# A change to a kernel

A Trainium2 kernel in raw Bass. Each change is traced through the code before it is run; then its result is given, and at the end why.

## The inputs

From the reference program:

~~~python
D_MODEL = 1024
BATCH = 1
SEQ = 2048
DEPTH = 1
DEC_BATCH = 8
DEC_SEQ = 8
PAST_LEN = 8192
PAGE_SIZE = 128
N_HEADS = 8
N_KV_HEADS = 2
HEAD_DIM = 64
GQA_GROUP = N_HEADS // N_KV_HEADS
N_IDX_HEADS = 8
D_IDX = 64
TOPK_MAX = 256
HGRN_HEADS = 4
HGRN_DK = 128
HGRN_DV = 128
HGRN_CHUNK = 64
NUM_BUCKETS = 32
MAX_EXACT = 16
MAX_DISTANCE = 128
ATTN_WIDTH = N_HEADS * HEAD_DIM
HGRN_WIDTH = HGRN_HEADS * HGRN_DV
MIX_WIDTH = ATTN_WIDTH + HGRN_WIDTH
D_FF = 4 * D_MODEL
QUERY_BLOCK = 128
EPS = 1e-6
kernel_name = "hymba_dsa_hgrn2_sandwich_step"
_drawn_inputs = setup_inputs
def setup_inputs(seed: int = 0) -> dict:
    key = jax.random.key(seed)
    ks = jax.random.split(key, 24)
    n_pages = PAST_LEN // PAGE_SIZE
    used = DEC_BATCH * n_pages
    n_phys = used + max(1, used // 4)
    proj = sum(_split_sizes())
    def nrm(k, shape, scale=1.0):
        return jax.random.normal(k, shape, dtype=jnp.float32) * scale
    def gain(k, shape):
        return 1.0 + nrm(k, shape, 0.02)
    page_table = jax.random.permutation(ks[0], n_phys)[:used].reshape(DEC_BATCH, n_pages).astype(jnp.int32)
    return {
        "x_prompt": nrm(ks[1], (BATCH, SEQ, D_MODEL)),
        "x_sample": nrm(ks[2], (DEC_BATCH, DEC_SEQ, D_MODEL)),
        "cache_k": nrm(ks[3], (DEPTH, n_phys, PAGE_SIZE, N_KV_HEADS, HEAD_DIM)),
        "cache_v": nrm(ks[4], (DEPTH, n_phys, PAGE_SIZE, N_KV_HEADS, HEAD_DIM)),
        "cache_idx_k": nrm(ks[5], (DEPTH, n_phys, PAGE_SIZE, D_IDX)),
        "state_hgrn": nrm(ks[6], (DEPTH, DEC_BATCH, HGRN_HEADS, HGRN_DK, HGRN_DV), 0.5),
        "page_table": page_table,
        "rel_bias": nrm(ks[7], (NUM_BUCKETS, N_HEADS), 0.5),
        "hgrn_lb_logits": nrm(ks[8], (DEPTH + 1, HGRN_HEADS * HGRN_DK)),
        "norm_pre_mix": gain(ks[9], (DEPTH, D_MODEL)),
        "norm_post_mix": gain(ks[10], (DEPTH, D_MODEL)),
        "norm_pre_mlp": gain(ks[11], (DEPTH, D_MODEL)),
        "norm_post_mlp": gain(ks[12], (DEPTH, D_MODEL)),
        "w_in": nrm(ks[13], (DEPTH, D_MODEL, proj), D_MODEL ** -0.5),
        "w_out": nrm(ks[14], (DEPTH, MIX_WIDTH, D_MODEL), MIX_WIDTH ** -0.5),
        "hgrn_out_norm": gain(ks[15], (DEPTH, HGRN_WIDTH)),
        "w_up": nrm(ks[16], (DEPTH, D_MODEL, D_FF), D_MODEL ** -0.5),
        "w_down": nrm(ks[17], (DEPTH, D_FF, D_MODEL), D_FF ** -0.5),
    }
def setup_inputs(seed=0):
    import zlib
    import numpy as np
    out = dict(_drawn_inputs(seed))
    spreads = {}
    factors = {'norm_post_mix': 10.737,
     'norm_pre_mlp': 37.81,
     'norm_post_mlp': 61.421,
     'hgrn_out_norm': 10.901,
     'rel_bias': 3.639,
     'cache_k': 3.232}
    for name, (base, spread) in spreads.items():
        noise = np.random.default_rng([zlib.crc32(name.encode()), seed]).standard_normal(out[name].shape)
        drawn = base * np.exp(spread * noise) if base else spread * noise
        out[name] = __import__('jax').numpy.asarray(drawn.astype(out[name].dtype))
    for name, factor in factors.items():
        out[name] = (out[name] * factor).astype(out[name].dtype)
    return out
~~~

## The kernel

This version passes the check below. Parts that the changes do not touch are left out, as marked.

~~~python
import math
from contextlib import ExitStack
import numpy as np
import concourse.bass as bass
from concourse import mybir
F32 = mybir.dt.float32
F32R = mybir.dt.float32r
BF16 = mybir.dt.bfloat16
I32 = mybir.dt.int32
ALU = mybir.AluOpType
ACT = mybir.ActivationFunctionType
AX = mybir.AxisListType
D = 1024
T = 2048
NS, TS = 8, 8
TA = T + NS * TS
P = 128
KD = D // P
HEADS, KVH, DH = 8, 2, 64
GROUP = HEADS // KVH
IH, DI = 8, 64
RH, DK = 4, 128
# ... lines 23 to 28 left out
C_Q, C_K, C_V, C_QI, C_KI, C_WI, C_RQ, C_RF, C_RI, C_RG, PROJ = np.cumsum(
# ... lines 30 to 33 left out
SKEW = 3 * P
LEVELS = 7
LEAST_K = 1e-37
ST = 512
NST = T // ST
class Chain:
    def __init__(self, eng, sem, base=0):
        self.eng, self.sem, self.base, self.n = eng, sem, base, 0
# ... lines 42 to 45 left out
def memory(nc, ctx):
    def sb(name, shape, dt=F32):
        return ctx.enter_context(nc.sbuf_tensor(name, shape, dt))
    def ps(name, shape, dt=F32):
        return ctx.enter_context(nc.psum_tensor(name, shape, dt))
    def sem(name):
        return nc.alloc_semaphore(name)
    return sb, ps, sem
# ... lines 54 to 60 stand in the diff
    SR = NS * TS
    KINDS = ("kv", "rg", "rf", "q", "rq", "qi", "ri")
    BY_ROWS = ("kv", "rg", "ri")
    NK = len(KINDS)
    PER = 4 * NK
    ALL = PER * NST
    END = NST - 1
    with ExitStack() as ctx:
        sb, ps, sem = memory(nc, ctx)
# ... lines 70 to 72 left out
        aT, aT_s = sb("hT", [P, 2, 2, KD, ST], F32R), sb("hT_sample", [P, KD, 2, SR], F32R)
# ... lines 74 to 80 stand in the diff
        qst = sb("q_stage", [P, 4, ST])
# ... lines 82 to 86 left out
        kst, bst = sb("k_stage", [P, 2, ST]), sb("b_stage", [P, 2, ST])
        gst, exg = sb("g_stage", [P, 4, ST]), sb("exp_neg_g", [P, 4, ST])
# ... lines 89 to 96 left out
        ident_in, gain_in, const_rdy, fold_in = sem("a_ident"), sem("a_gain"), sem("a_const"), sem("a_fold")
        w_in = [sem(f"a_w{b}") for b in range(RAW)]
        x0_in = [sem(f"a_x0{t}") for t in range(4)]
        hi_rdy, lo_rdy, w_used, u_done = sem("a_whi"), sem("a_wlo"), sem("a_wused"), sem("a_u")
        x_rdy, xs_in = sem("a_x_rdy"), sem("a_xs")
        sq_done, rs_done, rs_in = sem("a_sq"), sem("a_rs"), sem("a_rsin")
        h_rdy, turned, h_hi, h_lo = sem("a_h"), sem("a_hTps"), sem("a_hThi"), sem("a_hTlo")
        sq_s, rs_s, rs_s_in, hs_rdy, turned_s, hs_hi, hs_lo = (sem(f"a_s_{n}") for n in ("sq", "rs", "rsin", "h", "ps", "hi", "lo"))
        kv_rdy, g_mul, exf_done, q_rdy, rq_rdy, qi_rdy, v_rdy = (sem(f"a_{n}") for n in ("kv", "gmul", "exf", "q", "rq", "qi", "v"))
# ... lines 106 to 111 stand in the diff
        chain, lb_exp, one_rdy = sem("a_chain"), sem("a_lbexp"), sem("a_one")
# ... lines 113 to 136 left out
        with nc.Block() as block:
            @block.sync
            def _(sp):
# ... lines 140 to 156 left out
                def out(dst, src, done):
                    sp.dma_start(dst, src).then_inc(done, 16)
# ... lines 159 to 163 left out
                def store(i, p):
                    tok = slice(i * ST, (i + 1) * ST)
# ... lines 166 to 177 left out
                    if 12 <= p < 20:
                        c = (p - 12) // 2
                        if p % 2 == 0:
                            sp.wait_ge(k_rdy, 4 * i + c + 1)
                            out(sc["rkT"][c, :, tok], kst[:, c % 2, :], k_out[c % 2])
# ... lines 183 to 188 stand in the diff
                            out(sc["qT" if p == 15 else "qiT"][c, :, tok], qst[:, c, :], q_out[c])
# ... lines 190 to 196 left out
                def store_sample(p):
                    own = slice(T, TA)
# ... lines 199 to 233 left out
                for e in range(ALL + 3):
# ... lines 235 to 237 left out
                    if e >= 3:
                        store(*divmod(e - 3, PER))
                        if (e - 3) // PER == END:
                            store_sample((e - 3) % PER)
# ... lines 242 to 248 stand in the diff
                    sp.wait_ge(b_out[b], 32 * NST)
# ... lines 250 to 252 left out
            def _(pool):
                pool.dma_start(xs[:, :], io["x_sample"].rearrange("b t (o d) -> (b t) o d", o=1)[:, 0, :]).then_inc(xs_in, 16)
                for i in range(1, NST):
                    pool.wait_ge(turned, KD * i)
# ... lines 257 to 262 stand in the diff
                def hi(g):
# ... lines 264 to 282 left out
                def turned_high(i, k, b):
                    act.wait_ge(turned, KD * i + k + 1)
                    act.activation(aT[:, i % 2, 0, k, :], acc[:, b, :], ACT.Copy, scale=gain[:, k:k + 1]).then_inc(h_hi, 1)
                def leave(i, kind, n):
# ... lines 287 to 294 stand in the diff
                            act.wait_ge(r_rdy, 4 * i - 3 + n)
# ... lines 296 to 313 left out
                def sample(p):
# ... lines 315 to 344 left out
                        act.activation(flat(qist_s[:, :, :]), turned_rows("qi"), ACT.Copy, scale=0.125).then_inc(qi_s_rdy, 1)
# ... lines 346 to 352 stand in the diff
                hi(1)
# ... lines 354 to 356 left out
                for i in range(NST):
                    for p in range(PER):
# ... lines 359 to 366 left out
                        if 12 <= p < 20 and p % 2:
                            c = (p - 13) // 2
                            act.wait_ge(f_rdy, 4 * i + c + 1)
                            act.wait_ge(k_out[c % 2], 16 * (2 * i + c // 2))
# ... lines 371 to 376 stand in the diff
                        if (i, p) == (0, 0):
# ... lines 378 to 399 left out
            def _(dve):
# ... lines 401 to 458 left out
                def decay(i, c):
# ... lines 460 to 465 stand in the diff
                    one_over(e)
# ... lines 467 to 471 left out
                def sample(p):
# ... lines 473 to 478 left out
                        dve.tensor_tensor(gst_s, acc[0:SR, bank_s("rg"), :], ghb[0:SR, :], ALU.mult).then_inc(g_mul_s, 1)
# ... lines 480 to 497 left out
                    if p == 25:
                        dve.wait_ge(g_mul_s, 1)
# ... lines 500 to 505 stand in the diff
# ... lines 506 to 566 left out
            def _(pe):
# ... lines 568 to 614 left out
                for i in range(NST):
                    h = aT[:, i % 2, :, :, :]
                    for p in range(PER):
# ... lines 618 to 668 left out
                        if i < END and p >= 19 and p < 27:
# ... lines 670 to 677 left out
# ... lines 678 to 697 stand in the diff
# ... lines 698 to 701 left out
        AT = sb("pair_weights", [P, 2, RH, P])
        S = sb("state", [P, RH, P])
        mx = sb("mix_rows", [P, 2, RH, P])
        junk = sb("squares", [P, P])
# ... lines 706 to 717 stand in the diff
        ms_rdy, rs_done, mix_rdy, done = sem("r_ms"), sem("r_rs"), sem("r_mixr"), sem("r_done")
# ... lines 719 to 727 stand in the diff
            for par in range(2):
                body(NCH - 2 + par, NCH // 2 - 1, par)
# ... lines 730 to 736 stand in the diff
# ... lines 737 to 739 left out
        with nc.Block() as block:
            @block.sync
            def _(sp):
                def turned(dst, src, g, par, done):
                    sp.dma_start(dst[:, par, :, :], sc[src][:, :, bass.ds(g * P, P)].rearrange("h p t -> p h t")).then_inc(done[par], 16)
# ... lines 745 to 750 stand in the diff
                    sp.dma_start(vt[:, par, :, :].rearrange("p h v -> p (h v)"),
                                 sc["ri"][bass.ds(g * P, P), :]).then_inc(qv_in[par], 16)
                def load_gate(g, par):
                    sp.dma_start(gt[:, par, :, :].rearrange("p h v -> p (h v)"),
                                 sc["rg"][bass.ds(g * P, P), :]).then_inc(gate_rdy[par], 16)
                def store(g, par):
                    sp.wait_ge(done, g + 1)
# ... lines 758 to 774 stand in the diff
                            sp.dma_start(ahead[dst].ap(), io[n]).then_inc(x_ld, 16)
                        sp.wait_ge(x_zero, 2)
# ... lines 777 to 812 left out
                sp.dma_start(io["state_prompt"].rearrange("o b h d v -> d (o b h) v"), S[:, :, :]).then_inc(st_out, 16)
# ... lines 814 to 828 stand in the diff
                        m = 1 << l
                        if not (isinstance(g, int) and g == 0 and n < 3):
# ... lines 831 to 833 left out
                        _, bs, ref = halves(flat(bt[:, par, :, :]), l)
# ... lines 835 to 841 stand in the diff
                act.preload_act_table_set("natural_log_exp_and_others")
                act.dma_start(ahead["pages"][:, :], io["pages_by_half"]).then_inc(x_pages, 16)
# ... lines 844 to 850 left out
                def roots(g):
                    act.wait_ge(ms_rdy, g + 1)
                    act.activation(st[:, 2, :], st[:, 1, :], ACT.Ln).then_inc(rs_done, 1)
                    act.wait_ge(rs_done, 3 * g + 1)
# ... lines 855 to 873 stand in the diff
# ... lines 874 to 877 left out
                    for n in range(1, LEVELS):
# ... lines 879 to 886 left out
# ... lines 887 to 894 stand in the diff
                        act.wait_ge(s_done, g)
# ... lines 896 to 922 stand in the diff
# ... lines 923 to 938 left out
                def mix(g, j, par):
# ... lines 940 to 943 left out
                    for h in range(RH):
                        dve.scalar_tensor_tensor(mx[:, par, h, :], pO[:, par, h * P:(h + 1) * P], st[:, 3, h:h + 1],
                                                 gt[:, par, h, :], ALU.mult, ALU.mult).then_inc(mix_rdy, 1)
# ... lines 947 to 958 stand in the diff
                    def pick(slot):
                        dve.wait_ge(lv_done, SLOTS * g + slot + 1)
                        dve.wait_ge(cp_done, SLOTS * g + slot)
# ... lines 962 to 973 stand in the diff
                    dve.wait_ge(eb_done, g + 1)
                    dve.wait_ge(qv_in[par], 32 * j + 32)
# ... lines 976 to 978 left out
                    for n in range(LEVELS):
                        dve.wait_ge(exp_done, LEVELS * g + n + 1)
# ... lines 981 to 995 stand in the diff
                    pick(SLOTS - 1)
# ... lines 997 to 1004 stand in the diff
# ... lines 1005 to 1007 left out
            def _(pe):
                def body(g, j, par):
                    pe.wait_ge(k_in[par], 16 * j + 16)
                    pe.wait_ge(qv_in[par], 32 * j + 32)
                    def bank_free(slot):
                        if not (isinstance(g, int) and g == 0 and slot < 4):
                            pe.wait_ge(cp_done, SLOTS * g + slot - 3)
                        return lv[:, (slot + 2 * par) % 4, :]
# ... lines 1016 to 1024 stand in the diff
                                mm = pe.matmul(o[r:r + m, s + m:s + 2 * m], X[:, ORDER[n], s:s + m], X[:, ORDER[n], s + m:s + 2 * m],
                                               start=True, stop=True, skip_group_check=True)
# ... lines 1027 to 1040 stand in the diff
                                kdt = pe.transpose(pT[:, h * P:(h + 1) * P], kd[:, h, :], ident[:, :])
# ... lines 1042 to 1061 left out
WIDTH = [(i + 1) * P for i in range(NT)]
# ... lines 1063 to 1072 left out
def search_columns(dt, at):
# ... lines 1074 to 1080 stand in the diff
        gidx = sb("gather_idx", [P, NS, 8], I32)
        gkv = sb("gather_kv", [P, NS, 4], I32)
        keep = {n: sb(n, [P, w], I32) for n, w in (("F", NSRCH), ("flip", NSRCH), ("F_s", 1), ("flip_s", 1))}
        with ExitStack() as place:
            at = memory(nc, place)[0]
            at("ahead_skip", [P, SOFF[NT] + NEWC + 2 * T + 4 * IH * P + NT * IH + 3 * P + 64])
            ahead = {n: at(n, shape, dt) for n, shape, dt in (
                ("identX", [P, P], F32), ("pages", [P, NS], I32), ("odd_half", [P, 2], F32), ("base", [P, 2, NS], I32),
                ("qi_blocks", [P, NS, P], F32), ("wi_rows", [P, NS], F32), ("same_query", [P, 2, TS], F32),
                ("wi_blocks", [P, NS, P], F32), ("ki_new", [P, NS, TS], F32), ("unseen", [P, TS], I32), ("ki_rows", [P, 4, ST], F32))}
        with ExitStack() as place:
            at = memory(nc, place)[0]
            at("probs_skip", [P, PROBS_SKIP // 4])
            probs = at("probs", [P, 2, GROUP, T])
            entry = {"near": probs[:, 1, 1, :].rearrange("p (h w) -> p h w", h=HEADS),
                     "q": probs[:, 1, 2, 0:HEADS * P].rearrange("p (h t) -> p h t", h=HEADS),
# ... lines 1097 to 1103 stand in the diff
                sb = memory(nc, sctx)[0]
                score_s = sb("scoreS", [P, NEWC])
                first = {n: sb(n, shape, dt) for n, shape, dt in (
                    ("kiT", [P, T], F32), ("ki_high", [P, T], F32R), ("qi_rows", [P, 2, IH, P], F32), ("qi_parts", [P, 2, IH, P], F32R),
                    ("wi", [P, NT, IH], F32), ("later", [P, P], I32), ("bits", [P, 32], I32), ("bits_negated", [P, 32], I32),
                    ("fold", [P, P], F32), ("fold_twice", [P, P], F32))}
                own_semaphores(nc, index_sample, io, sc, score_s, gidx, first, ahead)
                own_semaphores(nc, score_prompt_and_search_sample, io, sc, score, score_s, keep, first)
                own_semaphores(nc, mark_sample, io, score_s, bad_s, keep)
            own_semaphores(nc, attend_sample_and_search_prompt, io, sc, bad_s, gkv, score, keep)
            own_semaphores(nc, mark_prompt_and_recur_sample, io, sc, score, keep, entry)
        own_semaphores(nc, attend_prompt, io, sc, probs, entry)
def load_index_queries(eng, sc, qr, n, done):
    i, b = SEARCHED[n], n % 2
    for half in range(2):
        src = sc["qiT"][:, 64 * half:64 * half + 64, i * P:(i + 1) * P].rearrange("b p t -> p b t")
        for r in range(0, P, 64):
            eng.dma_start(qr[r:r + 64, b, half:IH:2, :], src).then_inc(done, 16)
def score_prompt_and_search_sample(nc, io, sc, score, score_s, keep, first):
    UNITS = [(i, c, w, h) for i in SEARCHED for c, w in ([(0, WIDTH[i])] if WIDTH[i] <= 2 * ST else [(0, 2 * ST), (2 * ST, WIDTH[i] - 2 * ST)])
# ... lines 1124 to 1126 left out
        sb, ps, sem = memory(nc, ctx)
# ... lines 1128 to 1131 left out
        later = first["later"]
        dots = ps("dots", [P, DB, 2 * ST])
        pc, bt = ps("folded_counts", [P, ST])[:, 0:1], ps("bias_turned", [P, ST])[:, 0:SKEW]
# ... lines 1135 to 1146 left out
        fold, fold2, biti, bitn = (first[n] for n in ("fold", "fold_twice", "bits", "bits_negated"))
# ... lines 1148 to 1278 left out
def mark_prompt_and_recur_sample(nc, io, sc, score, keep, entry):
    LV = 3
# ... lines 1281 to 1285 left out
        sb, ps, sem = memory(nc, ctx)
# ... lines 1287 to 1298 left out
        later = sb("laterC", [P, P], I32)
        const_rdy, chain, side_rdy, F_rdy, bad_rdy = (sem("b_" + n) for n in ("const", "chain", "side", "F", "bad"))
# ... lines 1301 to 1303 left out
        ident, lmask, ind = sb("identS", [P, P]), sb("level_masksS", [P, LEVELS + 1, P], I32), sb("seq_of", [NQ, NS])
        S0 = sb("states", [P, NS * RH, P])
        eb, qe, kd = (sb(n, [P, RH, NQ]) for n in ("s_exp_b", "s_q_exp_b", "s_kd"))
        X = sb("s_factors", [P, LV, RH * NQ])
        AT, kdn, Vm = sb("s_pairs", [NQ, RH, NQ]), sb("s_kd_rows", [NQ, RH, P]), sb("v_by_seq", [NQ, NS, RH * P])
# ... lines 1309 to 1313 left out
        pick, ns_mm, ns_add = sem("s_pick"), sem("s_nsmm"), sem("s_nsadd")
# ... lines 1315 to 1545 left out
        sb, ps, sem = memory(nc, ctx)
# ... lines 1547 to 1550 left out
        bias = sb("bias_parts", [P, 2, HEADS, 2 * P], F32R)
        near, V, k_first, ident, fold = (entry[n] for n in ("near", "v", "k", "ident", "fold"))
        ET = sb("probs_T", [P, 3, 2, ST], F32R)
        OT = sb("attn_T", [P, 2, ST])
        least = sb("least_so_far", [P, 2, 4])
# ... lines 1556 to 1562 left out
        k_rdy = sem("p_k")
# ... lines 1564 to 1577 left out
        chunks = [(u, c) for u, (i, h) in enumerate(UNITS) for c in range(0, WIDTH[i], ST)]
# ... lines 1579 to 1900 left out
        sb, ps, sem = memory(nc, ctx)
        ident, qb, wd, e2, W, kn, unseen, G = (ahead[n] for n in (
            "identX", "qi_blocks", "wi_rows", "same_query", "wi_blocks", "ki_new", "unseen", "ki_rows"))
# ... lines 1904 to 2068 left out
        sb, ps, sem = memory(nc, ctx)
# ... lines 2070 to 2072 left out
        before, own = sb("y_before", [P, NG, P]), sb("y_own", [P, 2, Y * P])
        total, upto, base, zero = (sb(n, [P, P]) for n in ("y_total", "y_upto", "y_base", "y_zero"))
        own_new = sb("y_own_new", [P, TS])
        side, t = sb("y_side", [P, NEWC], BF16), sb("y_t", [P, 2, Y * P], BF16)
        fold, back, backb = sb("y_fold", [P, P]), sb("y_back", [P, P]), sb("y_back_bf", [P, P], BF16)
# ... lines 2078 to 2168 left out
        sb, ps, sem = memory(nc, ctx)
        ident = sb("identZ", [P, P])
        qb = sb("q_blocks", [P, NS, HQ])
# ... lines 2172 to 2175 left out
        turned = sb("turned", [P, TB, ST])
# ... lines 2177 to 2184 left out
        k_in, v_in = [sem(f"z_k{b}") for b in range(KB)], [sem(f"z_v{b}") for b in range(VB)]
# ... lines 2186 to 2506 left out
SR = NS * TS
# ... lines 2508 to 2525 left out
    RAW, SLOTS, AHEAD, UP_BANKS = 12, NPROD, 5, 8
# ... lines 2527 to 2537 left out
    ORDER = (P6, P7, P4, P1, P5, P2, P3)
# ... lines 2539 to 2549 left out
        _, _, sem = memory(nc, ctx)
# ... lines 2551 to 2610 left out
        a_in, b_in = [sem(f"d_a{b}") for b in range(A_RAW)], [sem(f"d_b{b}") for b in range(B_RAW)]
# ... lines 2612 to 2615 left out
        w_hi, w_lo, w_used = sem("d_w_hi"), sem("d_w_lo"), sem("d_w_used")
# ... lines 2617 to 2721 left out
                def load_b(m):
                    ph, j = divmod(m, HALF_K)
                    i, kp = ORDER[ph // 2], HALF_K * (ph % 2) + j
                    if m >= B_RAW:
                        sp.wait_ge(b_lo, m - B_RAW + 1)
                    if i in DOWN_PLAIN:
                        o, c = DOWN_PLAIN[i]
                        src = down[:, o, kp, c, :]
                    else:
                        src = sc["wt"][DOWN_SUMS[i], kp, :, :]
                    sp.dma_start(braw[:, m % B_RAW, :], src).then_inc(b_in[m % B_RAW], 16)
# ... lines 2733 to 3441 left out
_OUTS = [("y_prompt", (1, T, D)), ("y_sample", (NS, TS, D)),
         ("k_prompt", (1, 1, T, KVH, DH)), ("v_prompt", (1, 1, T, KVH, DH)), ("idx_k_prompt", (1, 1, T, DI)),
# ... lines 3444 to 3450 stand in the diff
def constants():
# ... lines 3452 to 3454 left out
    large = MAX_EXACT + (np.log(nf / np.float32(MAX_EXACT)) / np.float32(math.log(MAX_DIST / MAX_EXACT))
                         * np.float32(BUCKETS - MAX_EXACT)).astype(np.int32)
# ... lines 3457 to 3463 stand in the diff
    bits = np.array([1 << b for b in range(30, -1, -1)] + [0], np.uint32)
# ... lines 3465 to 3487 left out
    return {**sample, "ident": np.eye(P, dtype=np.float32), "least_count": wide(np.array(least, np.float32)),
# ... lines 3489 to 3495 stand in the diff
        for n in ("k", "v"):
            io[f"{n}_{g}"] = io[f"{n}_{g}"].rearrange("o b t n d -> (o b t) (n d)")
        io[f"idx_k_{g}"] = io[f"idx_k_{g}"].rearrange("o b t d -> (o b t) d")
# ... lines 3499 to 3506 stand in the diff
    from concourse.bass_utils import run_bass_kernel_spmd
# ... lines 3508 to 3511 left out
    io = {n: nc.dram_tensor("in_" + n, a.shape, mybir.dt.from_np(a.dtype), kind="ExternalInput").ap() for n, a in arrays.items()}
    for n, shape in _OUTS:
        io[n] = nc.dram_tensor("out_" + n, shape, F32, kind="ExternalOutput").ap()
    sc = {n: nc.dram_tensor("scratch_" + n, shape, F32).ap() for n, shape in _SCRATCH.items()}
    sc["bad"] = nc.dram_tensor("scratch_bad", (P, OFF[NT]), BF16).ap()
# ... lines 3517 to 3519 left out
~~~

## The check

Each version is built for the chip and then run in the instruction-level simulator with its race detector on. The run must end, and the outputs must be finite and agree with the reference within bounds. A version can fail by a data race, a semaphore race, a deadlock, NaN or inf, wrong values, a read of memory that it has not written, or a refusal by the build. The simulator fills memory that was never written with NaN and refuses most reads of bytes that still belong to an earlier tile.

## Change 1, to the kernel above

~~~diff
--- before.py
+++ after.py
@@ -54,7 +54,7 @@
 def own_semaphores(nc, stage, *args):
     with nc.cleanup_on_exit():
         stage(nc, *args)
-def projections(nc, io, sc):
+def projections(nc, io, sc, head):
     RAW = 3
     CW = 2 * ST
     KV = 328
@@ -74,7 +74,7 @@
         ident = sb("identA", [P, P])
         gain = sb("gain_pre_mix", [P, KD])
         lbl, lbt = sb("lb_logits", [P, 2, RH]), sb("lb_work", [P, 4, RH])
-        fold, one = sb("foldA", [P, SR]), sb("oneA", [P, 1])
+        fold, one, least = sb("foldA", [P, SR]), sb("oneA", [P, 1]), sb("least_k", [P, 1])
         smask, smask_s = sb("scan_mask", [P, ST]), sb("scan_mask_sample", [P, RH, SR])
         stat, stat_s = sb("row_stats", [P, 4, 4]), sb("row_stats_sample", [SR, 4])
         junk = sb("squares_in", [P, D], BF16)
@@ -106,6 +106,8 @@
         freed_by = {"kv": kv_rdy, "rg": g_mul, "rf": exf_done, "q": q_rdy, "rq": rq_rdy, "qi": qi_rdy, "ri": v_rdy}
         expg_done, g_rdy, exr_done, r_rdy = sem("a_expg"), sem("a_grdy"), sem("a_exr"), sem("a_rrdy")
         f_rdy, ln_done, k_rdy, b_rdy = sem("a_f"), sem("a_ln"), sem("a_krdy"), sem("a_brdy")
+        lnk_done, bk_rdy, head_in = sem("a_lnk"), sem("a_bkrdy"), sem("a_head")
+        bk_out = [sem(f"a_bkout{c}") for c in range(4)]
         kT_ps, kT_rdy, kT_out = sem("a_kTps"), sem("a_kTrdy"), [sem(f"a_kTout{j}") for j in range(2)]
         q_out, kv_out, v_out, g_out, r_out = ([sem(f"a_{n}out{t}") for t in range(4)] for n in ("q", "kv", "v", "g", "r"))
         k_out, b_out = ([sem(f"a_{n}out{b}") for b in range(2)] for n in "kb")
@@ -183,6 +185,10 @@
                         else:
                             sp.wait_ge(b_rdy, 4 * i + c + 1)
                             out(sc["rbT"][c, :, tok], bst[:, c % 2, :], b_out[c % 2])
+                    if p in (14, 16, 18, 20):
+                        c = (p - 14) // 2
+                        sp.wait_ge(bk_rdy, 4 * i + c + 1)
+                        out(sc["rbkT"][c, :, tok], exg[:, c, :], bk_out[c])
                     if p in (15, 23):
                         for c in range(4):
                             sp.wait_ge(q_rdy if p == 15 else qi_rdy, 4 * i + c + 1)
@@ -242,7 +248,7 @@
                 for t in range(4):
                     sp.wait_ge(q_out[t], 32 * NST)
                     sp.wait_ge(kv_out[t], 64 * NST)
-                    for s in (v_out, g_out, r_out):
+                    for s in (v_out, g_out, r_out, bk_out):
                         sp.wait_ge(s[t], 16 * NST)
                 for b in range(2):
                     sp.wait_ge(k_out[b], 32 * NST)
@@ -257,6 +263,24 @@
                     pool.dma_start(xt[:, :, :], io["x_prompt"][0, i * ST:(i + 1) * ST, :].rearrange("(t p) d -> p t d", p=P)).then_inc(x_rdy, 16)
                 pool.wait_ge(xs_in, 16)
                 pool.wait_ge(x_rdy, 16 * END)
+                pool.wait_ge(w_used, PER * END)
+                for b in range(2):
+                    pool.wait_ge(k_out[b], 32)
+                    pool.wait_ge(b_out[b], 32)
+                for c in range(4):
+                    pool.wait_ge(bk_out[c], 16)
+                    pool.wait_ge(r_out[c], 16)
+                for par in range(2):
+                    own = slice(par * P, (par + 1) * P)
+                    for dst, src in (("r_k", "rkT"), ("r_b", "rbT"), ("b_less_log_k", "rbkT"), ("r_q", "rqT")):
+                        pool.dma_start(head[dst][:, par, :, :], sc[src][:, :, own].rearrange("h p t -> p h t")).then_inc(head_in, 16)
+                    pool.wait_ge(v_out[par], 16)
+                    pool.wait_ge(g_out[par], 16)
+                    for dst, src in (("r_v", "ri"), ("r_g", "rg")):
+                        pool.dma_start(head[dst][:, par, :, :].rearrange("p h v -> p (h v)"), sc[src][own, :]).then_inc(head_in, 16)
+                for dst, src in (("identR", "ident"), ("level_mask_joined", "levels_joined"), ("level_masks_second", "levels_second")):
+                    pool.dma_start(head[dst].ap(), io[src]).then_inc(head_in, 16)
+                pool.wait_ge(head_in, 16 * 15)
             @block.scalar
             def _(act):
                 act.preload_act_table_set("natural_log_exp_and_others")
@@ -287,8 +311,7 @@
                     z = acc[:, bank(i, kind, n), :]
                     wait_unit(act, i, kind, n)
                     if kind == "rg":
-                        if i:
-                            act.wait_ge(g_rdy, 4 * i - 3 + n)
+                        act.wait_ge(bk_out[n], 16 * i)
                         act.activation(exg[:, n, :], z, ACT.Exp, scale=-1.0).then_inc(expg_done, 1)
                     elif kind == "rf":
                         if i:
@@ -346,7 +369,7 @@
                     if p == 27:
                         act.wait_ge(sT_ps, NK)
                         act.activation(vst_s, acc[0:SR, bank_s("ri"), :], ACT.Copy).then_inc(v_s_rdy, 1)
-                act.wait_ge(one_rdy, 1)
+                act.wait_ge(one_rdy, 2)
                 squares(0)
                 roots(0)
                 hi(0)
@@ -371,6 +394,9 @@
                             act.activation(kst[:, c % 2, :], fw[:, 0, :], ACT.Relu, bias=one[:, 0:1], scale=-1.0).then_inc(k_rdy, 1)
                             act.wait_ge(b_rdy, 4 * i + c)
                             act.activation(fw[:, 1, :], fw[:, 0, :], ACT.Ln).then_inc(ln_done, 1)
+                            act.wait_ge(k_rdy, 4 * i + c + 1)
+                            act.wait_ge(g_rdy, 4 * i + c + 1)
+                            act.activation(exg[:, c, :], kst[:, c % 2, :], ACT.Ln, bias=least[:, 0:1]).then_inc(lnk_done, 1)
                         hi(PER * i + p + 2)
                         if p % 4 == 3 and kind != "kv":
                             leave(i, kind, 3)
@@ -460,6 +486,9 @@
                     dve.wait_ge(ln_done, 4 * i + c + 1)
                     dve.wait_ge(b_out[c % 2], 16 * (2 * i + c // 2))
                     dve.tensor_tensor_scan(bst[:, c % 2, :], smask[:, :], fw[:, 1, :], 0.0, ALU.mult, ALU.add).then_inc(b_rdy, 1)
+                    dve.wait_ge(lnk_done, 4 * i + c + 1)
+                    dve.wait_ge(b_rdy, 4 * i + c + 1)
+                    dve.tensor_tensor(exg[:, c, :], bst[:, c % 2, :], exg[:, c, :], ALU.subtract).then_inc(bk_rdy, 1)
                 def query(i, c):
                     e = ex[:, c, :]
                     dve.wait_ge(exr_done, 4 * i + c + 1)
@@ -500,6 +529,7 @@
                         one_over(exg_s)
                         dve.tensor_tensor(gst_s, gst_s, exg_s, ALU.mult).then_inc(g_s_rdy, 1)
                 dve.memset(one[:, :], 1.0).then_inc(one_rdy, 1)
+                dve.memset(least[:, :], LEAST_K).then_inc(one_rdy, 1)
                 mean(0)
                 rows(0)
                 lo(0)
@@ -678,20 +708,17 @@
                             turn(i + 1, k, 6 + k % 2)
                         if i == END and p in (13, 17, 21, 25):
                             fold_sample(KINDS[p // 4 - 1])
-def recurrence_prompt(nc, io, sc, gidx, gkv, ahead):
+def recurrence_prompt(nc, io, sc, gidx, gkv, ahead, head):
     NCH = T // P
-    ORDER = [6, 5, 0, 1, 2, 3, 4]
-    SLOTS = LEVELS - 1
+    ORDER = [6, 5, 4, 0, 1, 2, 3]
+    JOINED = 3
+    SLOTS = 1 + LEVELS - JOINED
     SUBS = 2 * (LEVELS - 1)
     with ExitStack() as ctx:
         sb, ps, sem = memory(nc, ctx)
-        qt, kt, bt = (sb(n, [P, 2, RH, P]) for n in ("r_q", "r_k", "r_b"))
-        vt, gt = sb("r_v", [P, 2, RH, P]), sb("r_g", [P, 2, RH, P])
-        ident = sb("identR", [P, P])
-        joined = sb("level_mask_joined", [P, 1, P], I32)
-        second = sb("level_masks_second", [P, SLOTS - 1, RH * P // 2], I32)
-        lk, least = sb("log_k", [P, RH, P]), sb("least_k", [P, 1])
-        bk = sb("b_less_log_k", [P, 2, RH, P])
+        qt, kt, bt, bk, vt, gt = (head[n] for n in ("r_q", "r_k", "r_b", "b_less_log_k", "r_v", "r_g"))
+        ident, joined, second = (head[n] for n in ("identR", "level_mask_joined", "level_masks_second"))
+        sb("head_inputs", [P, (HEAD_SKIP + HEAD_BYTES - BEFORE_HEAD) // 4])
         mid = sb("minus_b_mid", [P, 2, RH])
         dif = sb("less_ref", [P, 2, RH * P])
         X = sb("level_factors", [P, LEVELS, RH * P])
@@ -706,12 +733,11 @@
         st = sb("head_stats", [P, 4, RH])
         lv = ps("levels", [P, 4, RH * P])
         pT, pO, pS = ps("kd_T", [P, RH * P]), ps("o", [P, 2, RH * P]), ps("s_new", [P, RH * P])
-        const_rdy, ident_rdy = sem("r_const"), sem("r_ident")
         k_in, b_in, qv_in = ([sem(f"r_{n}_in{b}") for b in range(2)] for n in ("k", "b", "qv"))
         gate_rdy = [sem(f"r_gate{b}") for b in range(2)]
         mix_out = [sem(f"r_mix{b}") for b in range(2)]
         sub_done, exp_done, eb_done = sem("r_sub"), sem("r_exp"), sem("r_eb")
-        least_rdy, lk_rdy, bk_rdy, kd_rdy = sem("r_least"), sem("r_lk"), sem("r_bk"), sem("r_kd")
+        kd_rdy, mid_rdy, zeroed = sem("r_kd"), sem("r_mid"), sem("r_zeroed")
         x_rdy, lv_done, cp_done = sem("r_x"), sem("r_lv"), sem("r_cp")
         qe_rdy, kdT_done, kdn_rdy = sem("r_qe"), sem("r_kdT"), sem("r_kdn")
         o_done, s_done, s_rdy, sq_done = sem("r_o"), sem("r_s"), sem("r_srdy"), sem("r_sq")
@@ -719,9 +745,11 @@
         vy_rdy, root_rdy, spare, st_out = sem("r_vy"), sem("r_root"), sem("r_spare"), sem("r_stout")
         x_zero, x_pages, x_base, x_idx, x_ld, x_rows = (sem("r_x_" + n) for n in ("zero", "pages", "base", "idx", "ld", "rows"))
         qb, wd, kn = (ahead[n] for n in ("qi_blocks", "wi_rows", "ki_new"))
-        def chunks(eng, body):
+        def chunks(eng, body, between=None):
             for par in range(2):
                 body(par, 0, par)
+                if between:
+                    between(par)
             with eng.Fori(1, NCH // 2 - 1) as j:
                 for par in range(2):
                     body(2 * j + par, j, par)
@@ -730,7 +758,7 @@
         def is_last(g):
             return isinstance(g, int) and g == NCH - 1
         def slot_of(n):
-            return max(n - 1, 0)
+            return max(n - JOINED + 1, 0)
         def halves(a, l):
             m = 1 << l
             v = a.rearrange("p (n w) -> p n w", w=2 * m)
@@ -745,6 +773,7 @@
                 def load_k(g, par):
                     turned(kt, "rkT", g, par, k_in)
                 def load_b(g, par):
+                    turned(bk, "rbkT", g, par, b_in)
                     turned(bt, "rbT", g, par, b_in)
                 def load_qv(g, par):
                     turned(qt, "rqT", g, par, qv_in)
@@ -758,17 +787,11 @@
                     sp.sem_inc(spare, 1)
                     sp.dma_start(sc["mix"][bass.ds(g * P, P), 512:1024],
                                  mx[:, par, :, :].rearrange("p h v -> p (h v)")).then_inc(mix_out[par], 16)
-                load_k(0, 0)
-                load_b(0, 0)
-                load_qv(0, 0)
-                sp.dma_start(joined[:, :, :], io["levels_joined"]).then_inc(const_rdy, 16)
-                sp.dma_start(second[:, :, :], io["levels_second"]).then_inc(const_rdy, 16)
-                sp.dma_start(ident[:, :], io["ident"]).then_inc(ident_rdy, 16)
-                load_k(1, 1)
-                load_b(1, 1)
-                load_qv(1, 1)
-                load_gate(0, 0)
-                load_gate(1, 1)
+                for par in range(2):
+                    sp.sem_inc(k_in[par], 16)
+                    sp.sem_inc(b_in[par], 32)
+                    sp.sem_inc(qv_in[par], 32)
+                    sp.sem_inc(gate_rdy[par], 16)
                 def index_inputs(r2):
                     if r2 == 0:
                         for dst, n in (("identX", "ident"), ("same_query", "same_query"), ("unseen", "unseen_new")):
@@ -814,15 +837,8 @@
                 sp.wait_ge(st_out, 16)
             @block.gpsimd
             def _(pool):
-                pool.memset(qb[:, :, :], 0.0).then_inc(x_zero, 1)
-                pool.memset(kn[:, :, :], 0.0).then_inc(x_zero, 1)
-                pool.wait_ge(x_idx, 12)
-                for n in range(4):
-                    pool.indirect_dma_start(ahead["ki_rows"][:, n, :], None, io["cache_idx_k"][0].rearrange("a (c r) d -> (a c) (r d)", c=16),
-                                            bass.IndirectOffsetOnAxis(ap=gidx[:, n, 0:1], axis=0)).then_inc(x_rows, 16)
                 def body(g, j, par):
-                    pool.wait_ge(b_in[par], 16 * j + 16)
-                    pool.wait_ge(bk_rdy, g + 1)
+                    pool.wait_ge(b_in[par], 32 * j + 32)
                     pool.sem_inc(spare, 1)
                     for n in range(1, LEVELS):
                         l = ORDER[n]
@@ -835,7 +851,16 @@
                         ref = ref.to_broadcast([P, RH * P // (2 * m), m])
                         pool.tensor_tensor(of, ref, kf, ALU.subtract).then_inc(sub_done, 1)
                         pool.tensor_tensor(os, bs, ref, ALU.subtract).then_inc(sub_done, 1)
-                chunks(pool, body)
+                def index_rows(par):
+                    if par == 0:
+                        pool.memset(qb[:, :, :], 0.0).then_inc(x_zero, 1)
+                        pool.memset(kn[:, :, :], 0.0).then_inc(x_zero, 1)
+                    else:
+                        pool.wait_ge(x_idx, 12)
+                        for n in range(4):
+                            pool.indirect_dma_start(ahead["ki_rows"][:, n, :], None, io["cache_idx_k"][0].rearrange("a (c r) d -> (a c) (r d)", c=16),
+                                                    bass.IndirectOffsetOnAxis(ap=gidx[:, n, 0:1], axis=0)).then_inc(x_rows, 16)
+                chunks(pool, body, index_rows)
                 pool.wait_ge(x_rows, 64)
             @block.scalar
             def _(act):
@@ -855,19 +880,15 @@
                     act.activation(st[:, 3, :], st[:, 2, :], ACT.Exp, scale=-0.5).then_inc(rs_done, 1)
                     act.wait_ge(rs_done, 3 * g + 2)
                     act.activation(st[:, 2, :], st[:, 3, :], ACT.Square).then_inc(rs_done, 1)
-                def log_k(g, j, par):
-                    act.wait_ge(k_in[par], 16 * j + 16)
-                    act.wait_ge(bk_rdy, g)
-                    act.activation(lk[:, :, :], kt[:, par, :, :], ACT.Ln, bias=least[:, 0:1]).then_inc(lk_rdy, 1)
                 def body(g, j, par):
                     first = isinstance(g, int) and g == 0
                     def decayed(h):
                         return act.activation(kd[:, h, :], bk[:, par, h, :], ACT.Exp, bias=bt[:, par, h, P - 1:P], scale=-1.0)
-                    act.wait_ge(b_in[par], 16 * j + 16)
+                    act.wait_ge(b_in[par], 32 * j + 32)
                     if not (isinstance(g, int) and g < 2):
                         act.wait_ge(s_rdy, g - 1)
                     act.activation(eb[:, par, :, :], bt[:, par, :, :], ACT.Exp).then_inc(eb_done, 1)
-                    act.wait_ge(bk_rdy, g + 1)
+                    act.wait_ge(mid_rdy, g + 1)
                     if not first:
                         act.wait_ge(lv_done, SLOTS * (g - 1) + 1)
                     H = P // 2
@@ -887,8 +908,6 @@
                         if n == 2:
                             decayed(2)
                             decayed(3).then_inc(kd_rdy, 1)
-                            if not is_last(g):
-                                log_k(g + 1, j + par, 1 - par)
                         if n == 3 and not first:
                             squares(g - 1, 1 - par)
                     if not first:
@@ -896,27 +915,14 @@
                         roots(g - 1)
                     act.wait_ge(kdT_done, g + 1)
                     act.activation(kdn[:, :, :].rearrange("p h t -> p (h t)"), pT[:, :], ACT.Copy).then_inc(kdn_rdy, 1)
-                act.wait_ge(least_rdy, 1)
-                log_k(0, 0, 0)
                 chunks(act, body)
                 squares(NCH - 1, 1)
                 roots(NCH - 1)
             @block.vector
             def _(dve):
-                dve.memset(least[:, :], LEAST_K).then_inc(least_rdy, 1)
-                dve.memset(AT[:, :, :, :], 0.0).then_inc(spare, 1)
-                dve.memset(S[:, :, :], 0.0).then_inc(spare, 1)
-                dve.wait_ge(spare, 2)
-                pages, odd, base = (ahead[n] for n in ("pages", "odd_half", "base"))
-                dve.wait_ge(x_pages, 32)
-                dve.tensor_scalar(base[:, 0, :], pages[:, :], 16.0, odd[:, 0:1], ALU.mult, ALU.add).then_inc(x_base, 1)
-                dve.tensor_scalar(base[:, 1, :], pages[:, :], 8.0, odd[:, 1:2], ALU.mult, ALU.add).then_inc(x_base, 1)
-                dve.wait_ge(x_base, 2)
-                for c in range(8):
-                    dve.tensor_scalar(gidx[:, :, c], base[:, 0, :], float(c), None, ALU.add).then_inc(x_idx, 1)
-                for c in range(4):
-                    dve.tensor_scalar(gkv[:, :, c], base[:, 1, :], float(c), None, ALU.add).then_inc(x_idx, 1)
-                dve.wait_ge(x_idx, 12)
+                dve.memset(AT[:, :, :, :], 0.0).then_inc(zeroed, 1)
+                dve.memset(S[:, :, :], 0.0).then_inc(zeroed, 1)
+                dve.wait_ge(zeroed, 2)
                 dve.sem_inc(mix_out[1], 16)
                 def add_state(g, par):
                     dve.wait_ge(o_done, g + 1)
@@ -947,12 +953,8 @@
                     dve.wait_ge(mix_rdy, RH * g + RH)
                     dve.sem_inc(done, 1)
                 def middle(g, j, par):
-                    dve.wait_ge(b_in[par], 16 * j + 16)
-                    dve.tensor_scalar(mid[:, par, :], bt[:, par, :, P // 2 - 1], -1.0, None, ALU.mult).then_inc(spare, 1)
-                def less_log_k(g, par):
-                    dve.wait_ge(lk_rdy, g + 1)
-                    dve.sem_inc(spare, 1)
-                    dve.tensor_tensor(bk[:, par, :, :], bt[:, par, :, :], lk[:, :, :], ALU.subtract).then_inc(bk_rdy, 1)
+                    dve.wait_ge(b_in[par], 32 * j + 32)
+                    dve.tensor_scalar(mid[:, par, :], bt[:, par, :, P // 2 - 1], -1.0, None, ALU.mult).then_inc(mid_rdy, 1)
                 def body(g, j, par):
                     first = isinstance(g, int) and g == 0
                     q = qt[:, par, :, :]
@@ -962,12 +964,10 @@
                         dve.sem_inc(spare, 1)
                         level = lv[:, (slot + 2 * par) % 4, :]
                         if slot == 0:
-                            if first:
-                                dve.wait_ge(const_rdy, 32)
                             dve.copy_predicated(AT[:, par, :, :], joined[:, :, :].to_broadcast([P, RH, P]),
                                                 level.rearrange("p (h t) -> p h t", h=RH)).then_inc(cp_done, 1)
                         else:
-                            l = ORDER[slot + 1]
+                            l = ORDER[slot + JOINED - 1]
                             _, out, _ = halves(flat(AT[:, par, :, :]), l)
                             _, of, _ = halves(level, l)
                             dve.copy_predicated(out, second[:, slot - 1, :].rearrange("p (n m) -> p n m", m=1 << l), of).then_inc(cp_done, 1)
@@ -981,15 +981,14 @@
                         _, x, _ = halves(X[:, ORDER[n], :], ORDER[n])
                         _, qs, _ = halves(flat(q), ORDER[n])
                         dve.tensor_tensor(x, x, qs, ALU.mult).then_inc(x_rdy, 1)
-                        if n >= 2:
-                            pick(n - 2)
+                        if n >= JOINED:
+                            pick(n - JOINED)
                         if n == 3 and not first:
                             add_state(g - 1, 1 - par)
                         if n == 4 and not first:
                             mean(g - 1)
                         if n == 4 and not is_last(g):
                             middle(g + 1, j + par, 1 - par)
-                            less_log_k(g + 1, 1 - par)
                     if not first:
                         root_one(g - 1)
                         root_two(g - 1)
@@ -997,8 +996,19 @@
                     if not first:
                         mix(g - 1, j - 1 + par, 1 - par)
                 middle(0, 0, 0)
-                less_log_k(0, 0)
-                chunks(dve, body)
+                def index_rows(par):
+                    if par == 1:
+                        return
+                    pages, odd, base = (ahead[n] for n in ("pages", "odd_half", "base"))
+                    dve.wait_ge(x_pages, 32)
+                    dve.tensor_scalar(base[:, 0, :], pages[:, :], 16.0, odd[:, 0:1], ALU.mult, ALU.add).then_inc(x_base, 1)
+                    dve.tensor_scalar(base[:, 1, :], pages[:, :], 8.0, odd[:, 1:2], ALU.mult, ALU.add).then_inc(x_base, 1)
+                    dve.wait_ge(x_base, 2)
+                    for c in range(8):
+                        dve.tensor_scalar(gidx[:, :, c], base[:, 0, :], float(c), None, ALU.add).then_inc(x_idx, 1)
+                    for c in range(4):
+                        dve.tensor_scalar(gkv[:, :, c], base[:, 1, :], float(c), None, ALU.add).then_inc(x_idx, 1)
+                chunks(dve, body, index_rows)
                 add_state(NCH - 1, 1)
                 mean(NCH - 1)
                 root_one(NCH - 1)
@@ -1016,9 +1026,9 @@
                     o = bank_free(0)
                     for h in range(RH):
                         pe.matmul(o[:, h * P:(h + 1) * P], kt[:, par, h, :], qt[:, par, h, :], start=True, stop=True, skip_group_check=True)
-                    for n in range(2):
+                    pe.wait_ge(x_rdy, LEVELS * g + JOINED)
+                    for n in reversed(range(JOINED)):
                         m = 1 << ORDER[n]
-                        pe.wait_ge(x_rdy, LEVELS * g + n + 1)
                         for h in range(RH):
                             for s in range(h * P, (h + 1) * P, 2 * m):
                                 r = s - h * P
@@ -1027,14 +1037,12 @@
                     mm.then_inc(lv_done, 1)
                     for slot in range(1, SLOTS):
                         o = bank_free(slot)
-                        pe.wait_ge(x_rdy, LEVELS * g + slot + 2)
+                        pe.wait_ge(x_rdy, LEVELS * g + slot + JOINED)
                         for h in range(RH):
-                            x = X[:, ORDER[slot + 1], h * P:(h + 1) * P]
+                            x = X[:, ORDER[slot + JOINED - 1], h * P:(h + 1) * P]
                             mm = pe.matmul(o[:, h * P:(h + 1) * P], x, x, start=True, stop=True)
                         mm.then_inc(lv_done, 1)
                         if slot == 3:
-                            if isinstance(g, int) and g == 0:
-                                pe.wait_ge(ident_rdy, 16)
                             pe.wait_ge(kd_rdy, g + 1)
                             pe.wait_ge(kdn_rdy, g)
                             for h in range(RH):
@@ -1074,7 +1082,11 @@
     nd0 = (len(dt) - 1) // 2
     return nd0, dt[:nd0] + at + dt[nd0:]
 PROBS_SKIP = 136000
-def attention(nc, io, sc):
+HEAD_SKIP, BEFORE_HEAD = 49152, 8800
+HEAD_TILES = (*((n, [P, 2, RH, P], F32) for n in ("r_q", "r_k", "r_b", "b_less_log_k", "r_v", "r_g")), ("identR", [P, P], F32),
+              ("level_mask_joined", [P, 1, P], I32), ("level_masks_second", [P, LEVELS - 3, RH * P // 2], I32))
+HEAD_BYTES = 4 * sum(math.prod(shape[1:]) for _, shape, _ in HEAD_TILES)
+def attention(nc, io, sc, head):
     with ExitStack() as ctx:
         sb, _, _ = memory(nc, ctx)
         bad_s = sb("badS", [P, NEWC], BF16)
@@ -1097,7 +1109,7 @@
                      "k": probs[:, 1, 2, HEADS * P:].rearrange("p (n t) -> p n t", n=KVH),
                      "v": probs[:, 1, 3, :].rearrange("p (i n d) -> p i n d", i=NT, n=KVH),
                      "ident": at("identP", [P, P])[:, :], "fold": at("foldP", [P, DH])[:, :]}
-        own_semaphores(nc, recurrence_prompt, io, sc, gidx, gkv, ahead)
+        own_semaphores(nc, recurrence_prompt, io, sc, gidx, gkv, ahead, head)
         with ExitStack() as pctx:
             score = memory(nc, pctx)[0]("score", [P, SOFF[NT]])
             with ExitStack() as sctx:
@@ -3444,7 +3456,7 @@
          ("state_prompt", (1, 1, RH, DK, DK)),
          ("k_sample", (1, NS, TS, KVH, DH)), ("v_sample", (1, NS, TS, KVH, DH)), ("idx_k_sample", (1, NS, TS, DI)),
          ("state_sample", (1, NS, RH, DK, DK))]
-_SCRATCH = {"qT": (4, P, TA), "qiT": (4, P, TA), "rqT": (RH, P, TA), "rkT": (RH, P, TA), "rbT": (RH, P, TA),
+_SCRATCH = {"qT": (4, P, TA), "qiT": (4, P, TA), "rqT": (RH, P, TA), "rkT": (RH, P, TA), "rbT": (RH, P, TA), "rbkT": (RH, P, T),
             "ri": (TA, 512), "rg": (TA, 512), "wi": (TA, IH), "kT": (P, TA), "kiT": (P, TA), "mix": (TA, D), "skew": (HEADS, P, SKEW),
             "x1": (TA, D), "hT_s": (P, KD * NS * TS), "xc": (2, 7, P, 4, 512), "hs": (7, 8, P, 16, 128),
             "ws": (16, 4, P, 512), "wt": (4, 16, P, 512)}
@@ -3457,7 +3469,7 @@
     bucket = np.where(n < MAX_EXACT, n, np.minimum(large, BUCKETS - 1))
     lev = np.stack([t == s] + [((t // (2 * m)) == (s // (2 * m))) & ((t % (2 * m)) < m) & ((s % (2 * m)) >= m)
                     for m in (1 << np.arange(LEVELS))], 1)
-    halves = [lev[:, l + 1, :].reshape(P, P >> (l + 1), 2 << l)[:, :, 1 << l:].reshape(P, P // 2) for l in range(LEVELS - 2)]
+    halves = [lev[:, l + 1, :].reshape(P, P >> (l + 1), 2 << l)[:, :, 1 << l:].reshape(P, P // 2) for l in range(LEVELS - 3)]
     second = np.stack([np.tile(a, (1, RH)) for a in halves], 1).astype(np.int32)
     dt_, at_ = split_search()
     least = [2 * TOPK - 1 - WIDTH[i] if i in at_ else TOPK for i in search_columns(dt_, at_)[1]]
@@ -3489,7 +3501,7 @@
             "bit_values": wide(bits.astype(np.float32)), "bits": wide(bits.view(np.int32)),
             "bits_negated": wide((bits ^ np.uint32(1 << 31)).view(np.int32)), "scan_mask": scan, "scan_mask_sample": scan_s,
             "bucket_of": (np.arange(BUCKETS)[:, None] == bucket[None, :]).astype(np.float32),
-            "levels": lev.astype(np.int32), "levels_joined": (lev[:, 0:1] | lev[:, 6:7] | lev[:, 7:8]).astype(np.int32), "levels_second": second, "later": (s > t).astype(np.int32)}
+            "levels": lev.astype(np.int32), "levels_joined": (lev[:, 0:1] | lev[:, 5:6] | lev[:, 6:7] | lev[:, 7:8]).astype(np.int32), "levels_second": second, "later": (s > t).astype(np.int32)}
 def views(io):
     io = dict(io)
     for g in ("prompt", "sample"):
@@ -3499,8 +3511,12 @@
     return io
 def trunk(nc, io, sc):
     io = views(io)
-    own_semaphores(nc, projections, io, sc)
-    attention(nc, io, sc)
+    with ExitStack() as place:
+        at = memory(nc, place)[0]
+        at("head_skip", [P, HEAD_SKIP // 4])
+        head = {n: at(n, shape, dt) for n, shape, dt in HEAD_TILES}
+    own_semaphores(nc, projections, io, sc, head)
+    attention(nc, io, sc, head)
     own_semaphores(nc, output_and_mlp, io, sc)
 def kernel(**inputs):
     import concourse.bacc as bacc
~~~

### Trace

1. Hunks in order.
- `projections` gains `head`, `least`, semaphores `lnk_done`, `bk_rdy`, `head_in`, four `bk_out`. SP stores `exg[:, c, :]` to `rbkT` at p = 14, 16, 18, 20. Pool loads 15 head tensors. The rg Exp waits on `bk_out`. ACT adds a Ln into `exg`, DVE a subtract, and `one_rdy` counts to 2.
- `recurrence_prompt`: ORDER [6,5,4,0,1,2,3], JOINED 3, SLOTS 5; tiles come from `head`; `log_k` and `less_log_k` go, with `bk_rdy`, `lk_rdy`, `least_rdy`, `const_rdy`, `ident_rdy`; `b_in` counts 32 per chunk; `mid_rdy` and `zeroed` are new; index work moves between chunks.
- Placement constants, `rbkT` scratch, masks and `trunk` change.

2. Is `exg` safe in its second use? ACT writes the rg Exp after `bk_out[n] >= 16*i`, so the previous store has landed. DVE inverts and multiplies it, raising `g_rdy`. ACT waits `g_rdy, 4*i+c+1` and `k_rdy, 4*i+c+1`, then writes Ln(kst + least). DVE waits `lnk_done` and `b_rdy` and subtracts in place; SP waits `bk_rdy`. For i=3, c=3 the values are 16 everywhere. Each RAW edge has its wait. A later Relu overwriting `kst` comes after an `f_rdy` wait, which DVE raises only after its `lnk_done` wait for that Ln; a later scan overwriting `bst` comes after DVE's own `b_rdy` wait for the scan that follows the subtract.

3. Can the new waits form a cycle? The DVE place of the gate work is left out. rg units are p 4..7 and the Ln is at p 13..19, so `g_rdy` should lead. On SP, `b_rdy` for c=0 is awaited at store p=13 and `bk_rdy` at p=14, in DVE's order. The store for c=3 is p=20, before the next i reaches rg. No cycle appears in printed lines. Whether `exg_s` aliases `exg` is also left out; that stays an open risk.

4. Is `least` written before its use? `memset(least, LEAST_K).then_inc(one_rdy, 1)` and ACT's `wait_ge(one_rdy, 2)` precede everything. It is a [P,1] fp32 bias, a legal operand.

5. Do the head loads read finished scratch? Columns 0..255 come from i=0. `k_out[b]` gets two stores per i, so 32 covers c=b and c=b+2. The second store is gated by ACT's `k_out >= 16*(2i+c//2)`, so counts cannot mix. `b_out` works likewise. `bk_out[c] >= 16` and `r_out[c] >= 16` cover one store each; `v_out[par]` and `g_out[par]` cover rows par*128. The total is 2*6+3 = 15 DMAs, and `head_in` waits for 240. Full counts mean the data has landed.

6. Do the head bytes sit on live projections data? Sizes: six tiles of 4096 = 24576, ident 512, joined 512, second 4*256*4 = 4096, in all 29696 bytes from 49152 to 78848. One parity half of `aT` is 2*8*512*4 = 32768 bytes. `w_used >= 84` means units 0..83 (i=0..2) are consumed; i=3 reads parity 1, and no turn follows since `i < END`. So parity 0 is dead. That `aT` starts near 49152 depends on lines 70 to 72, which are left out.

7. Does the recurrence avoid the head tiles? `head_inputs` has 49152+29696-8800 = 70048 bytes. The tiles before it: a 4104-column `badS` padded to 8224, gidx 256, gkv 128, keep about 192, sum 8800, if NEWC is 4104. It then ends at 78848, the head's end. Afterwards come mid 32, dif 4096, X 14336, about 12288 for eb, qe, kd and kdn, and AT 4096, S 2048, mx 4096, junk 512, st 64: about 120416. `ahead` starts near 8800+4*29896 = 128384 with the same estimate. About 8 KB remains.

8. Level joining. m=16 for ORDER[2]=4: output `o[r:r+16, s+16:s+32]` with r = 0, 32, 64, 96, all legal tile starts. Each has start=True and nothing accumulates, so clearing bits of the bank is harmless. Level 6, 5 and 4 blocks are disjoint and off the diagonal, so the reversed order does not alter values. `levels_joined` ORs indices 0, 5, 6, 7, and `levels_second` has levels 0..3, shape [P,4,256]. `pick` uses ORDER[slot+2]: slots 1..4 give levels 0..3, matching.

9. Counts. x_rdy: slot 0 waits 7g+3, slot 1 waits 7g+4, slot 4 waits 7g+7. DVE picks 0..3 at n=3..6 and pick 4 after. pick(0) follows x_rdy 7g+4, so PE has what it needs. `slot_of` gives 0,0,0,1,2,3,4.

10. Are PSUM banks still rotated correctly? The bank is `(slot + 2*par) % 4`. With 6 slots this equalled (6g+slot)%4. With 5 it does not. g=0 uses 0,1,2,3,0; g=1 uses 2,3,0,1,2. At g=1 slot 0 the wait is cp_done >= 2, yet bank 2 was slot 2's, needing 3. Slot 1 waits 3 and needs 4; slot 2 waits 4 and needs 5. `bank_free` alone is therefore too weak. The diagonal matmul precedes its own chunk's x_rdy wait, but slot 4 of g=0 has waited x_rdy 7, which DVE raises at n=6, after pick(2) at n=5, so DVE order covers bank 2. What can also close it, for every bank, is the PE's output matmul, which reads the complete AT of chunk g and so must wait cp_done 5g+5 first. If that is in body g, all banks are free at body g+1. Those lines (1042 on) are left out; `kdT_done, g+1` and the AT data dependence suggest the same body.

11. Removed waits. `bk` now arrives by DMA with `bt`: both on `b_in`, 32j+32 awaited by Pool, ACT and DVE. Readers of bk also read bt in the same or later instructions (`decayed` takes bt as bias; Pool's `os` follows `of`), so whatever gates `load_b` covers bk. ACT's need for `mid` is `mid_rdy, g+1`. Reuse of mid[par] follows exp_done of the older chunk. Pool may run further ahead, but dif is gated by its exp_done wait.

12. Initial increments: SP sets k_in 16, b_in 32, qv_in 32, gate 16, the values the old loads gave. The Trainium skill wants a DMA semaphore at 0 at first DMA use, but `dve.sem_inc(mix_out[1], 16)` is the same form and in passing code. At j=1 b_in needs 64, from two more DMAs.

13. Index work: Pool memsets after chunk 0, SP waits x_zero 2; chunks 0 and 1 need nothing more from SP, so no cycle. Pool's x_idx wait comes after body 1, DVE's increments after body 0. `zeroed` orders AT and S; the old `spare` wait is gone, so other `spare` increments are harmless.

14. Weighing: no certain fault. The riskiest access is the diagonal matmul into bank 2 at g=1, which `bank_free` alone does not cover; next are the head bytes under `aT`, closed by `pool.wait_ge(w_used, PER * END)`. A pass is the likelier forecast, with a data race the main alternative.

Verdict before the run: it passes the check (chance of passing: 75 in 100).

### Result

The version passed the check. It also gave the right result on a Trainium2 chip.

## Why change 1 passed

A near version failed with a data race:

~~~text
RaceCondition: Single-core race (core 0)
WRITE(minus_b_mid) without proper synchronization with prior op READ(minus_b_mid) which is Activation instruction #360, but this WRITE is only synchronized with Activation instructions through #355.
Prior Instruction I-6624 : ACT Activation out=[dt.float32@level_factors_set+3136:[[3584, 128], [1, 64]]] in=[dt.float32@r_b_set+64:[[1024, 128], [1, 64]], dt.float32@minus_b_mid_set:[[8, 128], [1, 1]], 1, 0] func=ActivationFunctionType.Exp 
[cut]
~~~

From that version to this one:

~~~diff
--- before.py
+++ after.py
@@ -738,5 +738,5 @@
         mix_out = [sem(f"r_mix{b}") for b in range(2)]
         sub_done, exp_done, eb_done = sem("r_sub"), sem("r_exp"), sem("r_eb")
-        kd_rdy, zeroed = sem("r_kd"), sem("r_zeroed")
+        kd_rdy, mid_rdy, zeroed = sem("r_kd"), sem("r_mid"), sem("r_zeroed")
         x_rdy, lv_done, cp_done = sem("r_x"), sem("r_lv"), sem("r_cp")
         qe_rdy, kdT_done, kdn_rdy = sem("r_qe"), sem("r_kdT"), sem("r_kdn")
@@ -889,4 +889,5 @@
                         act.wait_ge(s_rdy, g - 1)
                     act.activation(eb[:, par, :, :], bt[:, par, :, :], ACT.Exp).then_inc(eb_done, 1)
+                    act.wait_ge(mid_rdy, g + 1)
                     if not first:
                         act.wait_ge(lv_done, SLOTS * (g - 1) + 1)
@@ -954,5 +955,5 @@
                 def middle(g, j, par):
                     dve.wait_ge(b_in[par], 32 * j + 32)
-                    dve.tensor_scalar(mid[:, par, :], bt[:, par, :, P // 2 - 1], -1.0, None, ALU.mult).then_inc(spare, 1)
+                    dve.tensor_scalar(mid[:, par, :], bt[:, par, :, P // 2 - 1], -1.0, None, ALU.mult).then_inc(mid_rdy, 1)
                 def body(g, j, par):
                     first = isinstance(g, int) and g == 0
~~~

The easiest thing to break was the order between DVE's write and ACT's read of `minus_b_mid`. The old ACT body waited on `bk_rdy, g + 1`. That increment came from `less_log_k`, which DVE issued straight after `middle`, so it covered `mid` as well. The change deletes `less_log_k`, because `b_less_log_k` now arrives by DMA. `b_in` says only that `bt` has landed, not that DVE has negated its middle column.

The near version had no replacement: `middle` incremented `spare`, and ACT had no wait for it. Its message names an ACT Exp reading `minus_b_mid_set` at parity 0 and `r_b_set+64`, with nothing ordering the later WRITE against it. Likely this is chunk 0, with ACT reading before `middle(0, 0, 0)` wrote; the message does not print the chunk.

This version has `.then_inc(mid_rdy, 1)` on that write and `act.wait_ge(mid_rdy, g + 1)` before the level factors. Reuse is covered too: `middle(g + 1, ...)` runs at n == 4, after DVE's `exp_done` wait of `LEVELS * g + 5`, and ACT had read the same parity's older value in chunk g-1. The deciding rule, that a cross-engine write and read need a semaphore, comes from the message and a skill page. The chip run was also right.

The trace in hindsight. The forecast was right. Step 11 decided it: it takes up the removed waits and puts `mid_rdy, g+1` in place for `mid`, with reuse held by `exp_done`. It does so in one clause and does not say that `bk_rdy` had been the cover, while step 14 ranks the PSUM banks as the riskiest access. Two of the clauses are false, and neither bears on the verdict. Step 1 says that Pool loads 15 head tensors; it issues 15 DMAs into nine tensors, as step 5 counts. Step 12 says that SP's first increments are the values the old loads gave; the old `load_b` gave `b_in` 16 per chunk, and 32 is what the new one gives with two DMAs. Step 10 recounts correctly: g=1 slot 0 waits for cp_done 2 and needs 3. Steps 3 (the place of the gate work and an alias of `exg_s`), 6 (where `aT` starts), 7 (NEWC and the stage's other tiles) and 10 (the output matmul) rested on left-out lines. The result settles that none of these breaks the check.

To carry over. When a change deletes a producer whose semaphore also covered an earlier write on the same engine, list every buffer that the removed wait protected and find a new increment and wait for each that no remaining wait covers, small side tiles included.
